# Layer 1 gated-DeltaNet period schedule: reordering projection, prep, convolution taps and norm squares across TensorE, VectorE and ScalarE

A Trainium2 kernel in raw Bass, reviewed for correctness before it was run.

## The reference

~~~python
import jax, jax.numpy as jnp
from jax import lax
import numpy as np
D_MODEL = 1024
BATCH = 1
SEQ = 512
DEPTH = 2
HEAD_DIM = 64
ATTN_HEADS = (D_MODEL // 2) // HEAD_DIM
ATTN_KV_HEADS = ATTN_HEADS // 4
WINDOW = 128
ATTN_BLOCK = 128
ROPE_THETA = 10000.0
CONV_CH = D_MODEL // 2
CONV_WIDTH = 3
Q_W = ATTN_HEADS * HEAD_DIM
KV_W = ATTN_KV_HEADS * HEAD_DIM
EVEN_IN_W = Q_W + 2 * KV_W + 3 * CONV_CH
EVEN_MIX_W = Q_W + CONV_CH
DN_HEAD_DIM = 128
DN_HEADS = D_MODEL // DN_HEAD_DIM
DN_W = DN_HEADS * DN_HEAD_DIM
DN_CONV_WIDTH = 4
DN_CHUNK = 64
ODD_IN_W = 4 * DN_W + 2 * DN_HEADS
D_FF = -(-8 * D_MODEL // (3 * 256)) * 256
EPS = 1e-6
N_EVEN = (DEPTH + 1) // 2
N_ODD = DEPTH // 2
kernel_name = 'hybrid_swa_shortconv_gdn_block'
def rms_norm(x, g):
    xf = x.astype(jnp.float32)
    y = xf * lax.rsqrt(jnp.mean(xf * xf, axis=-1, keepdims=True) + EPS) * g.astype(jnp.float32)
    return y.astype(x.dtype)
def l2_norm(x):
    return x * lax.rsqrt(jnp.sum(x * x, axis=-1, keepdims=True) + EPS)
def rope_tables(seq_len):
    inv_freq = ROPE_THETA ** (-jnp.arange(0, HEAD_DIM, 2, dtype=jnp.float32) / HEAD_DIM)
    ang = jnp.arange(seq_len, dtype=jnp.float32)[:, None] * inv_freq[None, :]
    return jnp.cos(ang), jnp.sin(ang)
def apply_rope(x, cos, sin):
    xf = x.astype(jnp.float32)
    half = HEAD_DIM // 2
    x1, x2 = xf[..., :half], xf[..., half:]
    c, s = cos[None, :, None, :], sin[None, :, None, :]
    return jnp.concatenate([x1 * c - x2 * s, x2 * c + x1 * s], axis=-1).astype(x.dtype)
def causal_depthwise_conv(u, w):
    width, ch = w.shape
    return lax.conv_general_dilated(
        u, w[:, None, :].astype(u.dtype), window_strides=(1,), padding=[(width - 1, 0)],
        dimension_numbers=('NWC', 'WIO', 'NWC'), feature_group_count=ch)
def sliding_window_attention(q, k, v, sinks):
    bsz, t, h, d = q.shape
    kvh = k.shape[2]
    grp = h // kvh
    nb = t // ATTN_BLOCK
    qb = q.reshape(bsz, nb, ATTN_BLOCK, kvh, grp, d)
    def band(z):
        pad = jnp.zeros((bsz, ATTN_BLOCK, kvh, d), z.dtype)
        zp = jnp.concatenate([pad, z], axis=1).reshape(bsz, nb + 1, ATTN_BLOCK, kvh, d)
        return jnp.concatenate([zp[:, :-1], zp[:, 1:]], axis=2)
    kb, vb = band(k), band(v)
    s = jnp.einsum('bnqkgd,bnskd->bnkgqs', qb, kb,
                   preferred_element_type=jnp.float32) * (d ** -0.5)
    blk = jnp.arange(nb)[:, None] * ATTN_BLOCK
    q_pos = blk + jnp.arange(ATTN_BLOCK)[None, :]
    k_pos = blk - ATTN_BLOCK + jnp.arange(2 * ATTN_BLOCK)[None, :]
    diff = q_pos[:, :, None] - k_pos[:, None, :]
    valid = (diff >= 0) & (diff < WINDOW) & (k_pos[:, None, :] >= 0)
    s = jnp.where(valid[None, :, None, None], s, -jnp.inf)
    sink = jnp.broadcast_to(sinks.astype(jnp.float32).reshape(kvh, grp)[None, None, :, :, None, None],
                            s.shape[:-1] + (1,))
    p = jax.nn.softmax(jnp.concatenate([s, sink], axis=-1), axis=-1)[..., :-1]
    o = jnp.einsum('bnkgqs,bnskd->bnqkgd', p.astype(v.dtype), vb)
    return o.reshape(bsz, t, h * d)
def attn_conv_mixer(h, w_in, q_gain, k_gain, sinks, conv_w, w_out, cos, sin):
    bsz, t, _ = h.shape
    proj = h @ w_in
    q, k, v, gate_b, gate_c, xin = jnp.split(
        proj, np.cumsum([Q_W, KV_W, KV_W, CONV_CH, CONV_CH]).tolist(), axis=-1)
    q = apply_rope(rms_norm(q.reshape(bsz, t, ATTN_HEADS, HEAD_DIM), q_gain), cos, sin)
    k = apply_rope(rms_norm(k.reshape(bsz, t, ATTN_KV_HEADS, HEAD_DIM), k_gain), cos, sin)
    v = v.reshape(bsz, t, ATTN_KV_HEADS, HEAD_DIM)
    y_attn = sliding_window_attention(q, k, v, sinks)
    y_conv = gate_b * causal_depthwise_conv(gate_c * xin, conv_w)
    return jnp.concatenate([y_attn, y_conv], axis=-1) @ w_out
def chunk_gated_delta_rule(q, k, v, beta, g):
    bsz, t, h, dk = q.shape
    dv = v.shape[-1]
    n = t // DN_CHUNK
    def chunks(z):
        return z.reshape(bsz, n, DN_CHUNK, h, -1).transpose(0, 1, 3, 2, 4)
    q, k, v = chunks(q), chunks(k), chunks(v)
    beta = chunks(beta[..., None])[..., 0]
    gc = jnp.cumsum(chunks(g[..., None])[..., 0], axis=-1)
    idx = jnp.arange(DN_CHUNK)
    lower = idx[:, None] >= idx[None, :]
    strict = idx[:, None] > idx[None, :]
    gamma = jnp.exp(jnp.where(lower, gc[..., :, None] - gc[..., None, :], -jnp.inf))
    kb = k * beta[..., None]
    a_mat = jnp.where(strict, jnp.einsum('bnhcd,bnhsd->bnhcs', kb, k) * gamma, 0.0)
    m_mat = a_mat + jnp.eye(DN_CHUNK, dtype=a_mat.dtype)
    rhs = jnp.concatenate([v * beta[..., None], kb * jnp.exp(gc)[..., None]], axis=-1)
    sol = lax.linalg.triangular_solve(m_mat, rhs, left_side=True, lower=True, unit_diagonal=True)
    u, w = sol[..., :dv], sol[..., dv:]
    attn_intra = jnp.einsum('bnhcd,bnhsd->bnhcs', q, k) * gamma
    q_dec = q * jnp.exp(gc)[..., None]
    k_dec = k * jnp.exp(gc[..., -1:] - gc)[..., None]
    chunk_decay = jnp.exp(gc[..., -1])
    def step(state, xs):
        qd, kd, u_i, w_i, a_i, dec = xs
        v_new = u_i - jnp.einsum('bhcd,bhde->bhce', w_i, state)
        o = jnp.einsum('bhcd,bhde->bhce', qd, state) + jnp.einsum('bhcs,bhse->bhce', a_i, v_new)
        state = state * dec[..., None, None] + jnp.einsum('bhcd,bhce->bhde', kd, v_new)
        return state, o
    xs = tuple(jnp.moveaxis(z, 1, 0) for z in (q_dec, k_dec, u, w, attn_intra, chunk_decay))
    s0 = jnp.zeros((bsz, h, dk, dv), jnp.float32)
    _, o = lax.scan(step, s0, xs)
    return o.transpose(1, 0, 3, 2, 4).reshape(bsz, t, h, dv)
def gated_deltanet_mixer(h, w_in, conv_w, a_log, dt_bias, o_gain, w_out):
    bsz, t, _ = h.shape
    proj = h @ w_in
    qkv, z, b_logit, a_logit = jnp.split(
        proj, [3 * DN_W, 4 * DN_W, 4 * DN_W + DN_HEADS], axis=-1)
    qkv = jax.nn.silu(causal_depthwise_conv(qkv, conv_w)).astype(jnp.float32)
    q, k, v = jnp.split(qkv, 3, axis=-1)
    q = l2_norm(q.reshape(bsz, t, DN_HEADS, DN_HEAD_DIM)) * (DN_HEAD_DIM ** -0.5)
    k = l2_norm(k.reshape(bsz, t, DN_HEADS, DN_HEAD_DIM))
    v = v.reshape(bsz, t, DN_HEADS, DN_HEAD_DIM)
    beta = jax.nn.sigmoid(b_logit.astype(jnp.float32))
    g = -jnp.exp(a_log.astype(jnp.float32)) * jax.nn.softplus(
        a_logit.astype(jnp.float32) + dt_bias.astype(jnp.float32))
    o = chunk_gated_delta_rule(q, k, v, beta, g)
    zf = z.reshape(bsz, t, DN_HEADS, DN_HEAD_DIM).astype(jnp.float32)
    o = rms_norm(o, o_gain) * jax.nn.silu(zf)
    return o.reshape(bsz, t, DN_W).astype(h.dtype) @ w_out
def swiglu_ffn(h, w_gate_up, w_down):
    gate, up = jnp.split(h @ w_gate_up, 2, axis=-1)
    return (jax.nn.silu(gate) * up) @ w_down
def setup_inputs(seed: int = 0) -> dict:
    key = jax.random.key(seed)
    ks = jax.random.split(key, 20)
    nrm = lambda k_, shape, scale: jax.random.normal(k_, shape, jnp.float32) * scale
    dt = jnp.exp(jax.random.uniform(ks[12], (N_ODD, DN_HEADS), jnp.float32,
                                    np.log(1e-3), np.log(1e-1)))
    return {
        'x': nrm(ks[0], (BATCH, SEQ, D_MODEL), 1.0),
        'even_norm': 1.0 + nrm(ks[1], (N_EVEN, D_MODEL), 0.02),
        'even_w_in': nrm(ks[2], (N_EVEN, D_MODEL, EVEN_IN_W), D_MODEL ** -0.5),
        'even_q_gain': 1.0 + nrm(ks[3], (N_EVEN, HEAD_DIM), 0.02),
        'even_k_gain': 1.0 + nrm(ks[4], (N_EVEN, HEAD_DIM), 0.02),
        'even_sinks': nrm(ks[5], (N_EVEN, ATTN_HEADS), 0.5),
        'even_conv_w': nrm(ks[6], (N_EVEN, CONV_WIDTH, CONV_CH), CONV_WIDTH ** -0.5),
        'even_w_out': nrm(ks[7], (N_EVEN, EVEN_MIX_W, D_MODEL), EVEN_MIX_W ** -0.5),
        'odd_norm': 1.0 + nrm(ks[8], (N_ODD, D_MODEL), 0.02),
        'odd_w_in': nrm(ks[9], (N_ODD, D_MODEL, ODD_IN_W), D_MODEL ** -0.5),
        'odd_conv_w': nrm(ks[10], (N_ODD, DN_CONV_WIDTH, 3 * DN_W), DN_CONV_WIDTH ** -0.5),
        'odd_a_log': jnp.log(jax.random.uniform(ks[11], (N_ODD, DN_HEADS), jnp.float32, 1.0, 16.0)),
        'odd_dt_bias': dt + jnp.log(-jnp.expm1(-dt)),
        'odd_o_gain': 1.0 + nrm(ks[13], (N_ODD, DN_HEAD_DIM), 0.02),
        'odd_w_out': nrm(ks[14], (N_ODD, DN_W, D_MODEL), DN_W ** -0.5),
        'ffn_norm': 1.0 + nrm(ks[15], (DEPTH, D_MODEL), 0.02),
        'ffn_w_gate_up': nrm(ks[16], (DEPTH, D_MODEL, 2 * D_FF), D_MODEL ** -0.5),
        'ffn_w_down': nrm(ks[17], (DEPTH, D_FF, D_MODEL), D_FF ** -0.5),
    }
def reference(x, even_norm, even_w_in, even_q_gain, even_k_gain, even_sinks, even_conv_w,
              even_w_out, odd_norm, odd_w_in, odd_conv_w, odd_a_log, odd_dt_bias, odd_o_gain,
              odd_w_out, ffn_norm, ffn_w_gate_up, ffn_w_down):
    cos, sin = rope_tables(x.shape[1])
    for layer in range(DEPTH):
        i = layer // 2
        if layer % 2 == 0:
            x = x + attn_conv_mixer(rms_norm(x, even_norm[i]), even_w_in[i], even_q_gain[i],
                                    even_k_gain[i], even_sinks[i], even_conv_w[i],
                                    even_w_out[i], cos, sin)
        else:
            x = x + gated_deltanet_mixer(rms_norm(x, odd_norm[i]), odd_w_in[i], odd_conv_w[i],
                                         odd_a_log[i], odd_dt_bias[i], odd_o_gain[i],
                                         odd_w_out[i])
        x = x + swiglu_ffn(rms_norm(x, ffn_norm[layer]), ffn_w_gate_up[layer], ffn_w_down[layer])
    return x
_drawn_inputs = setup_inputs
def setup_inputs(seed=0):
    import zlib
    import numpy as np
    out = dict(_drawn_inputs(seed))
    spreads = {}
    factors = {'even_q_gain': 8.0,
     'even_k_gain': 8.0,
     'even_sinks': 64.0,
     'odd_norm': 4.319,
     'odd_o_gain': 17.691,
     'ffn_norm': 2.963}
    for name, (base, spread) in spreads.items():
        noise = np.random.default_rng([zlib.crc32(name.encode()), seed]).standard_normal(out[name].shape)
        drawn = base * np.exp(spread * noise) if base else spread * noise
        out[name] = __import__('jax').numpy.asarray(drawn.astype(out[name].dtype))
    for name, factor in factors.items():
        out[name] = (out[name] * factor).astype(out[name].dtype)
    return out
~~~

## The kernel before

This version passed the check below.

Parts that the change does not touch are left out, as marked.

~~~python
from contextlib import ExitStack
import numpy as np
import concourse.bass as bass
from concourse import mybir
F32 = mybir.dt.float32
F32R = mybir.dt.float32r
U32 = mybir.dt.uint32
ALU = mybir.AluOpType
ACT = mybir.ActivationFunctionType
AX = mybir.AxisListType
P = 128
T = 512
D = 1024
KT = D // P
HEAD = 64
NB = T // P
FF = 2816
FT = FF // P
FH = FT // 2
UW = P
DN_HEADS = 8
EPS = 1e-6
RING = 4
SLOT = FH * UW
NEG = -1e30
# ... lines 26 to 34 left out
U_END = U_DOWN1 + DOWN_UNITS
# ... lines 36 to 43 left out
K_ONES, K_EPS, K_N = 0, P, P + 1
C_ID, C_UP, C_LOW = 0, P, 2 * P
# ... lines 46 to 52 left out
R_GAIN = 0
R_QG = 32
R_KG = 33
R_SINK = 34
R_CONV0 = 42
R_ALOG = 54
R_DT = 62
R_OG = 70
R_HEAD = 71
R_BA = R_HEAD + 96
R_N = R_BA + 128
H_TAP, H_G, H_GC, H_BETA, H_NBETA, H_N = 0, 12, 16, 20, 24, 28
# ... lines 65 to 70 left out
def trunk(nc, xT, params, kept, consts0, consts1, w_in0, w_out0, w_gu0, w_down0, w_in1, w_out1, w_gu1, w_down1, outT):
    with ExitStack() as ctx:
        def sb(name, shape, dt=F32):
            return ctx.enter_context(nc.sbuf_tensor(name, shape, dt))
        def sem(name):
            return ctx.enter_context(nc.semaphore(name))
# ... lines 77 to 88 left out
        def sb0(name, shape, dt=F32):
            return l0.enter_context(nc.sbuf_tensor(name, shape, dt))
# ... lines 91 to 115 left out
        act_hi = lf.enter_context(nc.sbuf_tensor("act_hi", [P, FT, T], F32R))
        act_lo = lf.enter_context(nc.sbuf_tensor("act_lo", [P, FT, T], F32R))
        gs = lf.enter_context(nc.sbuf_tensor("gs", [P, 2, T], F32))
        us = lf.enter_context(nc.sbuf_tensor("us", [P, 2, T], F32))
# ... lines 120 to 135 left out
        W = sb("W", [P, 2, 2, P])
        WT = sb("WT", [P, 2, P])
        M = sb("M", [P, 2, 2, P])
        MT = sb("MT", [P, 2, 2, P])
        R = sb("R", [P, 2, 2, P])
        V = sb("V", [P, 2, 2, P])
        Y = sb("Y", [P, 2, P])
        XT = sb("XT", [P, 2, NB, P])
        S = sb("S", [P, P])
# ... lines 145 to 149 left out
        HP = sb("HP", [P, DN_HEADS, H_N])
# ... lines 151 to 157 left out
        bank = [ctx.enter_context(nc.psum_tensor(f"bank{i}", [P, T], F32)) for i in range(8)]
# ... lines 159 to 268 left out
        def _(pe):
# ... lines 270 to 278 left out
            def lo_passes(dst, unit0, src_hi, ks, last):
                w = unit_ap(w_lo, unit0)
                for n, k in enumerate(ks):
                    mm = pe.matmul(dst, w[:, k, :], src_hi[:, k, :], start=False,
                                   stop=last and n == len(ks) - 1)
                return mm
            def project(dst, unit0, rounds, ks=range(KT), src_hi=mov_hi, src_lo=mov_lo, first=True,
# ... lines 286 to 370 left out
            def ffn(u_gu, e_gu, u_down, e_down, z, fill, blk0):
                def gate_up(unit0, rounds, e_at, first=False):
                    for t in range(4):
                        if not first:
                            pe.wait_ge(taken, e_at + t + 1)
                        project(bank[t][:], unit0 + t, rounds,
                                each=filled(fill) if first and t == 0 else None)
                        if first and t == 0:
                            sum_squares(z)
                pe.wait_ge(taken, e_gu)
# ... lines 381 to 385 left out
                with pe.Fori(0, 4) as i:
                    for m in range(2):
                        for half in range(2):
                            if half == 0:
                                pe.wait_ge(taken, e_down + m - 1 + 2 * i)
                            part = slice(half * FH, (half + 1) * FH)
                            project(bank[m][:], u_down + 2 * m + half, i, range(FH),
                                    act_hi[:, part, :], act_lo[:, part, :],
                                    first=half == 0, last=half == 1)
            ffn(U_GU0, E_GU0, U_DOWN0, E_DOWN0, 1, 2, 0)
# ... lines 396 to 409 left out
            def gate_cumsum():
                step(pe, gt_vec, 0, "g")
                pe.matmul(bank[6][:, 0:32], upper[1], flat(sm[:, 6]), start=True,
                          stop=True).then_inc(gt_pe.sem, 1)
            def project_quarter(n, j):
                tile, part = divmod(j, 4)
                dst = bank[tile % 2][:]
                if part == 0:
                    if not isinstance(n, int) or n or tile > 1:
                        pe.wait_ge(taken, E_IN1 - 1 + tile + 4 * n)
                    pe.wait_ge(w_hi_ready, U_IN1 + tile + 1 + 4 * n)
                if part < 3:
                    ks = (range(0, 3), range(3, 6), range(6, 8))[part]
                    hi_passes(dst, U_IN1 + tile, mov_hi, mov_lo, ks, first=part == 0,
                              each=(lambda _, k0=ks[0]: pe.wait_ge(lo_ready, 8 * 3 + k0 + len(ks)))
                              if isinstance(n, int) and n == 0 and tile == 0 else None)
                else:
                    pe.wait_ge(w_lo_ready, U_IN1 + tile + 1 + 4 * n)
                    lo_passes(dst, U_IN1 + tile, mov_hi, range(KT), last=True).then_inc(passes, 1)
            def prep_sums(n):
                step(pe, pr_act, n, "sqk")
                step(pe, pr_vec, n - 1, "kdec")
                pe.matmul(bank[5][:], ones, nsq[:, 0, :], start=True, stop=True).then_inc(pr_pe.sem, 1)
                step(pe, pr_vec, n - 1, "bv")
                pe.matmul(bank[4][:], ones, nsq[:, 1, :], start=True, stop=True).then_inc(pr_pe.sem, 1)
            def prep_rows(n, par):
                step(pe, pr_act, n, "lnk")
                for c in range(NB):
                    mm = pe.matmul(bank[4][:, c * P:(c + 1) * P],
                                   hp[:, par, H_G + c:H_G + c + 1].to_broadcast([P, P]), upper[1],
                                   start=True, stop=True)
                mm.then_inc(pr_pe.sem, 1)
            def prep_gram(n, par):
                step(pe, pr_vec, n, "kn")
                for c in range(NB):
                    kc = qkv[:, par, 1, c * P:(c + 1) * P]
                    mm = pe.matmul(bank[5][:, c * P:(c + 1) * P], kc, kc, start=True, stop=True)
                mm.then_inc(pr_pe.sem, 1)
            def prep_turn_a(n):
                step(pe, pr_vec, n, "A3")
                for c in range(NB):
                    mm = pe.transpose(bank[5][:, c * P:(c + 1) * P], nA[:, c, :], ident[1])
                mm.then_inc(pr_pe.sem, 1)
            def prep_qk(n, par):
                step(pe, pr_act, n, "eR")
                step(pe, pr_vec, n, "qn")
                for c in range(NB):
                    mm = pe.matmul(bank[4][:, c * P:(c + 1) * P], qkv[:, par, 1, c * P:(c + 1) * P],
                                   qkv[:, par, 0, c * P:(c + 1) * P], start=True, stop=True)
                mm.then_inc(pr_pe.sem, 1)
            def prep_turn_kv(n, par, part):
                step(pe, pr_vec, n, "WT" if part == 1 else "att")
                dst = bank[5] if part == 1 else bank[4]
                for c in range(NB):
                    mm = pe.transpose(dst[:, c * P:(c + 1) * P], qkv[:, par, part, c * P:(c + 1) * P],
                                      ident[1])
                mm.then_inc(pr_pe.sem, 1)
            def inv_y(n, par, lvl):
                if lvl == 1:
                    step(pe, pr_vec, n, "R")
                    step(pe, iv_vec, n - 1, "M6")
                else:
# ... lines 472 to 506 left out
                if c == 0:
                    step(pe, sc_vec, n - 1, "gain")
                    step(pe, pr_pool, n, "qd")
                step(pe, sc_vec, n, f"vn{c}")
                o = bank[7][:, c * P:(c + 1) * P]
                if c:
                    pe.matmul(o, S[:], qd[:, par, c * P:(c + 1) * P], start=True, stop=False)
                mm = pe.matmul(o, vn[:], attT[:, par, c, :], start=c == 0, stop=True)
                if c < NB - 1:
                    mm = pe.matmul(bank[6][:, 2 * P:3 * P], kdec[:, par, c, :], vn[:], start=True,
                                   stop=True)
                mm.then_inc(sc_pe.sem, 1)
            def scan_sum(n):
                step(pe, sc_act, n, "sq")
                pe.matmul(bank[6][:], ones, osq, start=True, stop=True).then_inc(sc_pe.sem, 1)
            def period(n, par, rounds, proj, prep, inv, scan):
                other = 1 - par
                for j in range(16):
                    if prep and j == 0:
                        prep_sums(n - 1)
                    if proj:
                        project_quarter(n, j)
                        if isinstance(n, int) and n == 0 and j == 5:
                            gate_cumsum()
                    if inv:
                        if j in INV_Y:
                            inv_y(n - 2, par, INV_Y.index(j) + 1)
                        if j in INV_Z:
                            inv_z(n - 2, par, INV_Z.index(j) + 1)
                    if scan:
                        if j in SCAN_K:
                            scan_k(n - 3, other, SCAN_K.index(j) + 1)
                        if j in SCAN_V:
                            scan_v(n - 3, other, SCAN_V.index(j))
                        if j in SCAN_O:
                            scan_o(n - 3, other, SCAN_O.index(j))
                        if j == 13:
                            scan_sum(n - 3)
                    if prep:
                        if j == 3:
                            prep_rows(n - 1, other)
                        if j == 6:
                            prep_gram(n - 1, other)
                        if j == 9:
                            prep_turn_a(n - 1)
                        if j == 12:
                            prep_qk(n - 1, other)
                        if j == 13:
                            prep_turn_kv(n - 1, other, 1)
                        if j == 15:
                            prep_turn_kv(n - 1, other, 2)
            all_periods(pe, period)
            out_project(U_OUT1, E_OUT1, 4, range(KT))
            ffn(U_GU1, E_GU1, U_DOWN1, E_DOWN1, 3, 5, 11)
        @block.vector
        def _(dve):
            def gain_col(z, m):
                return prm[:, bass.ds(R_GAIN + 8 * z + m, 1)]
            def lo_of_x(count, lo, hi, xm, gain):
                dve.wait_ge(hi_ready, count)
                dve.scalar_tensor_tensor(out=lo, in0=xm, scalar=gain, in1=hi.bitcast(F32),
                                         op0=ALU.mult, op1=ALU.subtract).then_inc(lo_ready, 1)
            def fill_from_x(fill, z):
                for m in range(KT):
                    lo_of_x(8 * fill + m + 1, mov_lo[:, m, :], mov_hi[:, m, :], x[:, m, :],
                            gain_col(z, m))
            def fill_from(fill, n, src, k):
                dve.wait_ge(hi_ready, 8 * fill + n + 1)
# ... lines 575 to 592 left out
            def head_rope(n):
# ... lines 594 to 599 left out
                dve.tensor_tensor(qk[:, n, :], rope_c[:, n % 2, :], rope_s[:],
                                  ALU.add).then_inc(hd_rope.sem, 1)
            def take_conv(n):
                grp, r = divmod(n - 6, 6)
# ... lines 604 to 619 left out
            def conv_taps(c):
                dve.wait_ge(cc_tap, c + 1)
                t = c % 2
                for j in (1, 2):
                    if j == 2:
                        step(dve, cc_vec, c, "tap1")
                    dve.scalar_tensor_tensor(out=conv0[:, t, :], in0=cx[:, t, j:j + T],
                                             scalar=prm[:, R_CONV0 + 3 * c + j:R_CONV0 + 3 * c + j + 1],
                                             in1=conv0[:, t, :], op0=ALU.mult,
                                             op1=ALU.add).then_inc(cc_vec.sem, 1)
            def softmax_max(n):
                b, g = divmod(n, 2)
# ... lines 632 to 645 left out
                dve.tensor_tensor(sgap[:, r, :], prm[:, R_SINK + 4 * g:R_SINK + 4 * g + 4], nmx[:, r, :],
                                  ALU.add).then_inc(sm_max.sem, 1)
            def softmax_den(n):
                r = n % 2
                step(dve, sm_exp, n, "sink")
                dve.tensor_tensor(den2[:, r, :], den[:, r, :], esink[:, r, :],
                                  ALU.add).then_inc(sm_den.sem, 1)
                step(dve, sm_den, n, "sum")
                dve.reciprocal(rden[:, r, :], den2[:, r, :]).then_inc(sm_den.sem, 1)
# ... lines 655 to 682 left out
            def residual(xm, src, npass):
                dve.wait_ge(passes, npass)
                dve.tensor_tensor(xm, src, xm, ALU.add).then_inc(taken, 1)
            def out_project(u0, z, fill):
                for m in range(KT):
# ... lines 688 to 744 left out
            step(dve, gt_act, 0, "ebeta")
            gate(dve.tensor_scalar(sm[:, 1], sm[:, 0], 1.0, None, ALU.add))
            after_gate("plus1")
            gate(dve.reciprocal(sm[:, 2], sm[:, 1]))
# ... lines 749 to 751 left out
            gate(dve.tensor_scalar(HP[:, :, H_NBETA:H_NBETA + NB], by_head, -1.0, None, ALU.mult))
            gate(dve.tensor_tensor(sm[:, 3], bt[:, :, 8:16], over_chunks(prm[:, R_DT:R_DT + 8]), ALU.add))
            after_gate("z")
            gate(dve.scalar_tensor_tensor(out=sm[:, 4], in0=sm[:, 3], scalar=-1.0, in1=sm[:, 3],
# ... lines 756 to 758 left out
            after_gate("relu")
            gate(dve.tensor_tensor(sm[:, 1], sm[:, 7], sm[:, 5], ALU.add))
            after_gate("softplus")
            gate(dve.scalar_tensor_tensor(out=sm[:, 6], in0=sm[:, 1], scalar=-1.0,
                                          in1=over_chunks(esum[:]), op0=ALU.mult, op1=ALU.mult))
            after_gate("g")
            gate(dve.tensor_copy(HP[:, :, H_G:H_G + NB], sm[:, 6].rearrange("p c h -> p h c")))
            step(dve, gt_pe, 0, "cum")
            gate(dve.tensor_copy(HP[:, :, H_GC:H_GC + NB],
                                 bank[6][:, 0:32].rearrange("p (c h) -> p h c", h=8)))
            after_gate("gc_h")
            def take(n, tile):
                dve.wait_ge(passes, U_IN1 + tile + 1 + 4 * n)
                src = bank[tile % 2][:]
                if tile < 3:
                    step(dve, taps, n - 1, ("q3", "k3", "v3")[tile])
                    if isinstance(n, int) and n == 0:
                        dve.wait_ge(zeroed, 3)
                    dst = u[:, tile, 3:T + 3]
                else:
                    dst = dno[:, bass.ds(n, 1), :].rearrange("p a n -> p (a n)")
                dve.tensor_tensor(dst, src, rstd[:], ALU.mult).then_inc(taken, 1)
            def conv_taps1(n, par, part):
                step(dve, tap0, n, "qkv"[part])
                for j in range(1, 4):
                    if j > 1:
                        step(dve, taps, n, "qkv"[part] + str(j - 1))
                    dve.scalar_tensor_tensor(out=qkv[:, par, part, :], in0=u[:, part, j:j + T],
                                             scalar=hp[:, par, H_TAP + 4 * part + j:H_TAP + 4 * part + j + 1],
                                             in1=qkv[:, par, part, :], op0=ALU.mult,
                                             op1=ALU.add).then_inc(taps.sem, 1)
            def prep(ins):
                ins.then_inc(pr_vec.sem, 1)
            def prep_norms(n, par):
                step(dve, pr_act, n, "rsk")
                prep(dve.tensor_tensor(qkv[:, par, 1, :], qkv[:, par, 1, :], nrs[:, 1, :], ALU.mult))
                prep(dve.scalar_tensor_tensor(out=qkv[:, par, 0, :], in0=qkv[:, par, 0, :],
                                              scalar=float(P) ** -0.5, in1=nrs[:, 0, :], op0=ALU.mult,
                                              op1=ALU.mult))
            def prep_gaps(n, par):
                step(dve, pr_pe, n, "rows")
                step(dve, pr_vec, n - 1, "kdec")
                step(dve, pr_pool, n - 1, "gamU")
                for c in range(NB):
                    prep(dve.tensor_scalar(gam[:, c, :], bank[4][:, c * P:(c + 1) * P],
                                           hp[:, par, H_GC + c:H_GC + c + 1], None, ALU.subtract))
                step(dve, pr_vec, n, "d3")
                prep(dve.scalar_tensor_tensor(out=gam[:], in0=gam[:], scalar=-1.0, in1=gam[:],
                                              op0=ALU.mult, op1=ALU.min))
            def prep_a(n, par):
                step(dve, pr_pe, n, "gram")
                step(dve, pr_pool, n, "gamL")
                step(dve, pr_pe, n - 1, "turnA")
                for c in range(NB):
                    prep(dve.scalar_tensor_tensor(out=nA[:, c, :], in0=bank[5][:, c * P:(c + 1) * P],
                                                  scalar=hp[:, par, H_NBETA + c:H_NBETA + c + 1],
                                                  in1=gamL[:, c, :], op0=ALU.mult, op1=ALU.mult))
            def diag(lvl):
                return over_chunks(c_(C1_DIAG + P * (lvl - 1), 1), 2)
            def prep_att(n, par):
                step(dve, sc_pe, n - 2, "o3")
                step(dve, pr_pe, n, "qk")
                step(dve, pr_pool, n, "gamU")
                prep(dve.tensor_tensor(attT[:, par], chunks(bank[4][:]), gamU[:], ALU.mult))
            def prep_w(n, par):
                step(dve, pr_pe, n, "turnA")
                aT = bank[5][:].rearrange("p (q two n) -> p q two n", two=2, n=P)
                a = nA[:].rearrange("p (q two) n -> p q two n", two=2)
                prep(dve.tensor_tensor(W[:, par], aT[:, :, 0], a[:, :, 1], ALU.add))
                prep(dve.tensor_tensor(WT[:], aT[:, :, 1], a[:, :, 0], ALU.add))
                step(dve, pr_vec, n, "WT")
                prep(dve.tensor_tensor(M[:, par], WT[:], over_chunks(c_(C1_PAIR, 1), 2), ALU.mult))
                step(dve, pr_vec, n, "m")
                prep(dve.tensor_tensor(M[:, par], M[:, par], over_chunks(ident[1], 2), ALU.add))
                step(dve, pr_vec, n, "M")
                prep(dve.tensor_tensor(R[:, par], M[:, par], diag(1), ALU.mult))
            def prep_kv(n, par):
                step(dve, pr_pe, n, "turnK")
                step(dve, pr_act, n, "gam")
                prep(dve.tensor_tensor(kdec[:, par], chunks(bank[5][:]),
                                       gam[:, :, P - 1:P].to_broadcast([P, NB, P]), ALU.mult))
                step(dve, pr_pe, n, "turnV")
                prep(dve.tensor_tensor(bv[:, par], chunks(bank[4][:]),
                                       along(hp[:, par, H_BETA:H_BETA + NB]), ALU.mult))
                prep(dve.tensor_copy(decb[:, par, :], chunks(eR[:])[:, :, P - 1]))
                prep(dve.tensor_copy(betab[:, par, :], hp[:, par, H_NBETA:H_NBETA + NB]))
            def inv(ins):
                ins.then_inc(iv_vec.sem, 1)
# ... lines 847 to 850 left out
            def inv_x(n, par, lvl):
                xt = XT[:, par].rearrange("p (q two) n -> p q two n", two=2)
                step(dve, iv_pe, n, f"Z{lvl}")
                inv(dve.tensor_tensor(M[:, par], pairs(bank[2][:, 2 * P:]), M[:, par], ALU.add))
                step(dve, iv_vec, n, f"M{lvl}")
                if lvl < 6:
# ... lines 857 to 861 left out
                if lvl == 1:
                    step(dve, pr_pool, n, "V")
                inv(dve.tensor_tensor(MT[:, par], pairs(bank[3][:, 0:2 * P]), MT[:, par], ALU.add))
                step(dve, iv_vec, n, f"T{lvl}")
                if lvl < 6:
# ... lines 867 to 871 left out
            def scan_r(n, par, c):
                step(dve, sc_pe, n, f"k{c}")
                step(dve, sc_pe, n, f"v{c - 1}")
                step(dve, pr_vec, n, "beta")
                scan(dve.scalar_tensor_tensor(out=R1[:], in0=bank[6][:, 0:P],
                                              scalar=betab[:, par, c:c + 1], in1=bv[:, par, c, :],
                                              op0=ALU.mult, op1=ALU.add))
            def scan_vn(n, par, c):
                step(dve, sc_pe, n, f"v{c}")
                step(dve, sc_pe, n - 1 if c == 0 else n, "o3" if c == 0 else f"o{c - 1}")
                scan(dve.tensor_copy(vn[:], bank[6][:, P:2 * P]))
            def scan_s(n, par, c):
# ... lines 884 to 886 left out
                else:
                    scan(dve.scalar_tensor_tensor(out=S[:], in0=S[:], scalar=decb[:, par, c:c + 1],
                                                  in1=bank[6][:, 2 * P:3 * P], op0=ALU.mult,
                                                  op1=ALU.add))
            def scan_gain(n):
                step(dve, sc_act, n, "sq")
                step(dve, silu, n + 1, "z")
                step(dve, sc_vec, n - 1, "out")
                z = dno[:, bass.ds(n, 1), :].rearrange("p a n -> p (a n)")
# ... lines 896 to 902 left out
            def period(n, par, rounds, proj_, prep_, inv, scan_):
                other = 1 - par
                if proj_:
                    step(dve, taps, n - 2, "v3")
                    step(dve, pr_vec, n - 2, "beta")
                    dve.tensor_copy(hp[:, par, :], HP[:, bass.ds(n, 1), :].rearrange("p a n -> p (a n)")
                                    ).then_inc(fetched, 1)
                for j in range(16):
                    if inv:
                        if j in INV_Y:
                            inv_y(n - 2, par, INV_Y.index(j) + 1)
                        if j in INV_Z:
                            inv_x(n - 2, par, INV_Z.index(j) + 1)
                    if scan_:
                        if j in SCAN_K:
                            scan_r(n - 3, other, SCAN_K.index(j) + 1)
                        if j in SCAN_V:
                            scan_vn(n - 3, other, SCAN_V.index(j))
                        if j in SCAN_O and j != SCAN_O[3]:
                            scan_s(n - 3, other, SCAN_O.index(j))
                        if j == 12:
                            scan_gain(n - 3)
                    if proj_ and j % 4 == 3:
                        take(n, j // 4)
                    if proj_ and j in (4, 8, 12):
                        conv_taps1(n, par, j // 4 - 1)
                    if prep_:
                        if j == 3:
                            prep_norms(n - 1, other)
                        if j == 4:
                            prep_gaps(n - 1, other)
                        if j == 8:
                            prep_a(n - 1, other)
                        if j == 10:
                            prep_w(n - 1, other)
                        if j == 13:
                            prep_att(n - 1, other)
                if prep_:
                    prep_kv(n - 1, other)
                if scan_:
                    scan_out(n - 3)
                for k in {8: range(6), 9: (6,), 10: (7,)}.get(n if isinstance(n, int) else 0, ()):
                    fill_from(4, k, dno, k)
            all_periods(dve, period)
            out_project(U_OUT1, 3, 5)
            ffn(U_GU1, E_GU1, U_DOWN1, E_DOWN1, 3, 11, None, None)
        @block.scalar
        def _(act):
            def exp_table():
                act.preload_act_table_set("natural_log_exp_and_others")
            def silu_table():
                act.preload_act_table_set("silu_and_others")
            act.dma_start(prm[:], params).then_inc(prm_loaded, 16)
            for j in range(4):
                act.dma_start(flat(x[:, 2 * j:2 * j + 2, :]), xT[:, 2 * T * j:2 * T * (j + 1)]
                              ).then_inc(x_loaded[j], 16)
            act.dma_start(kpt[:], kept).then_inc(kept_loaded, 16)
            act.dma_start(cst0[:], consts0).then_inc(cst_loaded, 16)
            exp_table()
            def split(unit0, rounds=0):
                act.wait_ge(unit_loaded[unit0 % RING], 16 * (unit0 // RING + 1) + 16 * rounds)
                if not (isinstance(rounds, int) and unit0 + RING * rounds < 2):
                    act.wait_ge(passes, unit0 - 1 + RING * rounds)
                n = unit_tiles(unit0) * UW
# ... lines 967 to 1025 left out
            for n in range(18):
# ... lines 1027 to 1036 left out
                if 8 <= n < 16:
                    softmax_exp(n - 8)
                if n >= 12 and (n - 11) % 2 == 1:
                    b = (n - 12) // 2
                    act.wait_ge(pv_done, 2 * b + 2)
# ... lines 1042 to 1104 left out
            act.activation(esum[:], prm[:, R_ALOG:R_ALOG + 8], ACT.Exp).then_inc(gt_act.sem, 1)
            step(act, gt_vec, 0, "copied")
            act.activation(sm[:, 0], bt[:, :, 0:8], ACT.Exp, scale=-1.0).then_inc(gt_act.sem, 1)
            step(act, gt_vec, 0, "nabs")
            act.activation(sm[:, 5], sm[:, 4], ACT.Exp).then_inc(gt_act.sem, 1)
            step(act, gt_act, 0, "eabs")
            act.activation(sm[:, 5], sm[:, 5], ACT.Ln, bias=1.0).then_inc(gt_act.sem, 1)
            def first_tap1(n, par, part):
                act.wait_ge(fetched, n + 1)
                act.wait_ge(taken, E_IN1 + part + 1 + 4 * n)
                step(act, pr_pe, n - 2, "turnV")
                step(act, pr_pool, n - 2, "qd")
                act.activation(qkv[:, par, part, :], u[:, part, 0:T], ACT.Copy,
                               scale=hp[:, par, H_TAP + 4 * part:H_TAP + 4 * part + 1]
                               ).then_inc(tap0.sem, 1)
            def prep(ins):
                ins.then_inc(pr_act.sem, 1)
            def prep_squares(n, par):
                step(act, silu, n, "v")
                step(act, pr_pe, n - 1, "sumk")
                for part in range(2):
                    prep(act.activation(nsq[:, part, :], qkv[:, par, part, :], ACT.Square))
            def prep_norms(n):
                step(act, pr_vec, n - 1, "qn")
                for part, name in ((0, "q"), (1, "k")):
                    step(act, pr_pe, n, "sum" + name)
                    prep(act.activation(nrs[:, part, :], bank[5 - part][:], ACT.Ln, bias=eps_col))
                    step(act, pr_act, n, "ln" + name)
                    prep(act.activation(nrs[:, part, :], nrs[:, part, :], ACT.Exp, scale=-0.5))
            def prep_decays(n):
                step(act, pr_vec, n, "d3")
                step(act, pr_pool, n - 1, "qd")
                step(act, pr_vec, n - 1, "dec")
                prep(act.activation(eR[:], bank[4][:], ACT.Exp))
                step(act, pr_vec, n, "gap")
                prep(act.activation(flat(gam[:]), flat(gam[:]), ACT.Exp))
            def scan_square(n):
                step(act, sc_pe, n, "o3")
                step(act, sc_pe, n - 1, "sum")
                act.activation(osq, bank[7][:], ACT.Square).then_inc(sc_act.sem, 1)
            def scan_norm(n):
                step(act, sc_pe, n, "sum")
                step(act, sc_vec, n - 1, "out")
                act.activation(ors[:], bank[6][:], ACT.Ln, bias=eps_col,
                               scale=1.0 / P).then_inc(sc_act.sem, 1)
                step(act, sc_act, n, "log")
                act.activation(ors[:], ors[:], ACT.Exp, scale=-0.5).then_inc(sc_act.sem, 1)
            def period(n, par, rounds, proj_, prep_, inv, scan_):
                other = 1 - par
                if prep_:
                    prep_squares(n - 1, other)
                    prep_norms(n - 1)
                if proj_:
                    split(U_IN1 + 2, n)
                    first_tap1(n, par, 0)
                if prep_:
                    prep_decays(n - 1)
                if proj_:
                    split(U_IN1 + 3, n)
                    first_tap1(n, par, 1)
                if proj_:
                    split(U_IN1 + 4, n)
                    first_tap1(n, par, 2)
                if scan_:
                    scan_square(n - 3)
                    scan_norm(n - 3)
                if proj_ or prep_:
                    silu_table()
                    if isinstance(n, int) and n == 0:
                        act.nop().then_inc(silu.sem, 1)
                    else:
                        act.wait_ge(taken, E_IN1 + 4 * n)
                        z = dno[:, bass.ds(n - 1, 1), :].rearrange("p a n -> p (a n)")
                        act.activation(z, z, ACT.Silu).then_inc(silu.sem, 1)
                    if proj_:
                        for part, name in enumerate("qkv"):
                            step(act, taps, n, name + "3")
                            act.activation(qkv[:, par, part, :], qkv[:, par, part, :],
                                           ACT.Silu).then_inc(silu.sem, 1)
                        split(U_IN1 + 5, n)
                    exp_table()
                for k in {8: range(6), 9: (6,), 10: (7,)}.get(n if isinstance(n, int) else 0, ()):
                    act.wait_ge(passes, U_OUT1)
                    step(act, sc_vec, k, "out")
                    fill_from(dno, k)
            all_periods(act, period)
            out_project(U_OUT1, E_OUT1, 3)
            ffn(U_GU1, E_GU1, U_DOWN1, E_DOWN1, 11, None)
            act.wait_ge(out_done, 16 * KT)
        @block.gpsimd
        def _(pool):
            def add_squares(z):
                many(pool, norm_sum, z)
                pool.memset(sqsum[:], 0.0).then_inc(added.sem, 1)
            def add_square(z, m, m_abs):
                pool.wait_ge(squared, 8 * z + m_abs + 1)
                pool.wait_ge(added.sem, 9 * z + 1 + m_abs)
                pool.tensor_tensor(sqsum[:], sqsum[:], sq[:, m % 2, :], ALU.add).then_inc(added.sem, 1)
            def split(unit0, rounds=0):
                pool.wait_ge(w_hi_ready, unit0 + 1 + RING * rounds)
# ... lines 1205 to 1264 left out
            def prep_masks(n):
                step(pool, pr_act, n, "gam")
                step(pool, pr_vec, n - 1, "att")
                prep(pool.tensor_tensor(gamL[:], gam[:], over_chunks(lower[1]), ALU.mult))
                step(pool, pr_pool, n, "gamL")
                prep(pool.tensor_tensor(gamU[:], gam[:], over_chunks(upper[1]), ALU.mult))
            def prep_mt(n, par):
                step(pool, pr_vec, n, "W")
                step(pool, iv_vec, n - 2, "XA")
                prep(pool.tensor_tensor(MT[:, par], W[:, par], over_chunks(c_(C1_PAIR, 1), 2), ALU.mult))
                step(pool, pr_pool, n, "m")
                prep(pool.tensor_tensor(MT[:, par], MT[:, par], over_chunks(ident[1], 2), ALU.add))
                step(pool, pr_pool, n, "MT")
                prep(pool.tensor_tensor(V[:, par], MT[:, par], over_chunks(c_(C1_DIAG, 1), 2), ALU.mult))
            def prep_decayed(n, par):
                step(pool, pr_vec, n, "qn")
                step(pool, pr_act, n, "eR")
                step(pool, sc_pe, n - 2, "o3")
                prep(pool.tensor_tensor(kd[:, par, :], qkv[:, par, 1, :], eR[:], ALU.mult))
                prep(pool.tensor_tensor(qd[:, par, :], qkv[:, par, 0, :], eR[:], ALU.mult))
            def period(n, par, rounds, proj_, prep_, inv, scan_):
                other = 1 - par
                if proj_:
                    split(U_IN1 + 2, n)
                if prep_:
                    prep_masks(n - 1)
                if proj_:
                    split(U_IN1 + 3, n)
                if prep_:
                    prep_mt(n - 1, other)
                if proj_:
                    split(U_IN1 + 4, n)
                if prep_:
                    prep_decayed(n - 1, other)
                if proj_:
                    split(U_IN1 + 5, n)
            all_periods(pool, period)
# ... lines 1302 to 1305 left out
MIX_ORDER = [4, 5, 6, 7, 0, 1, 2, 3]
INV_Y = (0, 2, 5, 8, 10, 13)
INV_Z = (1, 4, 7, 9, 12, 15)
SCAN_V = (0, 4, 7, 10)
SCAN_O = (1, 5, 8, 11)
SCAN_K = (3, 6, 9)
# ... lines 1312 to 1359 left out
def kernel(**inputs):
# ... lines 1361 to 1382 left out
    params = np.concatenate([
        cols(a["even_norm"][0]), cols(a["ffn_norm"][0]), cols(a["odd_norm"][0]), cols(a["ffn_norm"][1]),
        np.tile(a["even_q_gain"][0], 2)[:, None], np.tile(a["even_k_gain"][0], 2)[:, None],
# ... lines 1386 to 1403 left out
    for name, v in arrays.items():
        arrays[name] = np.ascontiguousarray(v)
        aps.append(nc.dram_tensor(name, v.shape, F32, kind="ExternalInput").ap())
    outT = nc.dram_tensor("outT", (KT, P, T), F32, kind="ExternalOutput").ap()
# ... lines 1408 to 1411 left out
~~~

## The change

The change tightens the software pipeline of the DeltaNet layer. TensorE issues each projection quarter before the norm sums, so dense work comes first, and it turns V one slot earlier. VectorE spreads the three convolution taps of a part over three slots and pulls `prep_a` and `prep_kv` forward. ScalarE squares q and k as soon as their SiLU is done, one period earlier, so the next period opens directly with the norm sums.

~~~diff
--- before.py
+++ after.py
@@ -521,12 +521,12 @@
                 pe.matmul(bank[6][:], ones, osq, start=True, stop=True).then_inc(sc_pe.sem, 1)
             def period(n, par, rounds, proj, prep, inv, scan):
                 other = 1 - par
                 for j in range(16):
+                    if proj:
+                        project_quarter(n, j)
                     if prep and j == 0:
                         prep_sums(n - 1)
-                    if proj:
-                        project_quarter(n, j)
                         if isinstance(n, int) and n == 0 and j == 5:
                             gate_cumsum()
                     if inv:
                         if j in INV_Y:
@@ -552,9 +552,9 @@
                         if j == 12:
                             prep_qk(n - 1, other)
                         if j == 13:
                             prep_turn_kv(n - 1, other, 1)
-                        if j == 15:
+                        if j == 14:
                             prep_turn_kv(n - 1, other, 2)
             all_periods(pe, period)
             out_project(U_OUT1, E_OUT1, 4, range(KT))
             ffn(U_GU1, E_GU1, U_DOWN1, E_DOWN1, 3, 5, 11)
@@ -777,17 +777,17 @@
                     dst = u[:, tile, 3:T + 3]
                 else:
                     dst = dno[:, bass.ds(n, 1), :].rearrange("p a n -> p (a n)")
                 dve.tensor_tensor(dst, src, rstd[:], ALU.mult).then_inc(taken, 1)
-            def conv_taps1(n, par, part):
-                step(dve, tap0, n, "qkv"[part])
-                for j in range(1, 4):
-                    if j > 1:
-                        step(dve, taps, n, "qkv"[part] + str(j - 1))
-                    dve.scalar_tensor_tensor(out=qkv[:, par, part, :], in0=u[:, part, j:j + T],
-                                             scalar=hp[:, par, H_TAP + 4 * part + j:H_TAP + 4 * part + j + 1],
-                                             in1=qkv[:, par, part, :], op0=ALU.mult,
-                                             op1=ALU.add).then_inc(taps.sem, 1)
+            def conv_tap(n, par, part, j):
+                if j == 1:
+                    step(dve, tap0, n, "qkv"[part])
+                else:
+                    step(dve, taps, n, "qkv"[part] + str(j - 1))
+                dve.scalar_tensor_tensor(out=qkv[:, par, part, :], in0=u[:, part, j:j + T],
+                                         scalar=hp[:, par, H_TAP + 4 * part + j:H_TAP + 4 * part + j + 1],
+                                         in1=qkv[:, par, part, :], op0=ALU.mult,
+                                         op1=ALU.add).then_inc(taps.sem, 1)
             def prep(ins):
                 ins.then_inc(pr_vec.sem, 1)
             def prep_norms(n, par):
                 step(dve, pr_act, n, "rsk")
@@ -921,25 +921,25 @@
                         if j in SCAN_O and j != SCAN_O[3]:
                             scan_s(n - 3, other, SCAN_O.index(j))
                         if j == 12:
                             scan_gain(n - 3)
-                    if proj_ and j % 4 == 3:
-                        take(n, j // 4)
-                    if proj_ and j in (4, 8, 12):
-                        conv_taps1(n, par, j // 4 - 1)
                     if prep_:
                         if j == 3:
                             prep_norms(n - 1, other)
                         if j == 4:
                             prep_gaps(n - 1, other)
-                        if j == 8:
+                        if j == 7:
                             prep_a(n - 1, other)
                         if j == 10:
                             prep_w(n - 1, other)
                         if j == 13:
                             prep_att(n - 1, other)
-                if prep_:
-                    prep_kv(n - 1, other)
+                        if j == 15:
+                            prep_kv(n - 1, other)
+                    if proj_ and j % 4 == 3:
+                        take(n, j // 4)
+                    elif proj_ and j >= 4:
+                        conv_tap(n, par, j // 4 - 1, j % 4 + 1)
                 if scan_:
                     scan_out(n - 3)
                 for k in {8: range(6), 9: (6,), 10: (7,)}.get(n if isinstance(n, int) else 0, ()):
                     fill_from(4, k, dno, k)
@@ -1119,14 +1119,13 @@
                                ).then_inc(tap0.sem, 1)
             def prep(ins):
                 ins.then_inc(pr_act.sem, 1)
             def prep_squares(n, par):
-                step(act, silu, n, "v")
-                step(act, pr_pe, n - 1, "sumk")
+                step(act, silu, n, "k")
+                step(act, pr_vec, n - 1, "qn")
                 for part in range(2):
                     prep(act.activation(nsq[:, part, :], qkv[:, par, part, :], ACT.Square))
             def prep_norms(n):
-                step(act, pr_vec, n - 1, "qn")
                 for part, name in ((0, "q"), (1, "k")):
                     step(act, pr_pe, n, "sum" + name)
                     prep(act.activation(nrs[:, part, :], bank[5 - part][:], ACT.Ln, bias=eps_col))
                     step(act, pr_act, n, "ln" + name)
@@ -1151,9 +1150,8 @@
                 act.activation(ors[:], ors[:], ACT.Exp, scale=-0.5).then_inc(sc_act.sem, 1)
             def period(n, par, rounds, proj_, prep_, inv, scan_):
                 other = 1 - par
                 if prep_:
-                    prep_squares(n - 1, other)
                     prep_norms(n - 1)
                 if proj_:
                     split(U_IN1 + 2, n)
                     first_tap1(n, par, 0)
@@ -1180,8 +1178,10 @@
                         for part, name in enumerate("qkv"):
                             step(act, taps, n, name + "3")
                             act.activation(qkv[:, par, part, :], qkv[:, par, part, :],
                                            ACT.Silu).then_inc(silu.sem, 1)
+                            if name == "k":
+                                prep_squares(n, par)
                         split(U_IN1 + 5, n)
                     exp_table()
                 for k in {8: range(6), 9: (6,), 10: (7,)}.get(n if isinstance(n, int) else 0, ()):
                     act.wait_ge(passes, U_OUT1)
~~~

## The check

The check is the build for the chip, then a run in the instruction-level simulator with its race detector on. The run must end, and the outputs must be finite and agree with the reference within bounds. The ways it can end:

A. it passes
B. a data race: two accesses to the same memory (SBUF, PSUM or DRAM) that nothing orders, a PSUM bank conflict among them
C. a semaphore race: a wait that different increments can meet, or an increment or clear that is not ordered with a wait and can change what the wait sees
D. deadlock or hang: instructions wait on each other for ever, whether the build finds the cycle, the simulator stops, or the run times out
E. NaN or inf turns up in an output or on the way
F. wrong values: finite, but they differ from the reference by more than the check allows
G. a read of memory that was never written or still holds another tile's data, or an access out of bounds
H. the build refuses the kernel: no space, an operand or instruction that the hardware rules do not allow, or a check of the builder such as low-precision accumulation
I. the chip stops the program with an error

## The review, before the run

**Place that deserves the least trust: the head of the TensorE slot loop.** After the change it reads:

`if proj:` / `project_quarter(n, j)` / `if prep and j == 0:` / `prep_sums(n - 1)` / `if isinstance(n, int) and n == 0 and j == 5:` / `gate_cumsum()`

The last `if` kept its indentation while the block above it was swapped. It used to belong to `if proj:` and now belongs to `if prep and j == 0:`. Its own condition asks for `j == 5`, so no trip satisfies both. `gate_cumsum()` is never emitted, for any n, whatever `prep` is in period 0.

What depends on it:
- `gate_cumsum` holds the matmul of `upper[1]` with `sm[:, 6]` into `bank[6][:, 0:32]`, with `.then_inc(gt_pe.sem, 1)`. It is the only increment of `gt_pe` in the code shown. The old code called it once, so the count goes from 1 to 0.
- VectorE executes `step(dve, gt_pe, 0, "cum")` before copying `bank[6][:, 0:32]` into `H_GC`. This stands before `all_periods(dve, period)`. It needs one increment and gets none.

The rest stops behind it:
- VectorE never reaches its period 0, so `fetched` stays 0 and no `take(0, ...)` increments `taken`.
- TensorE runs tiles 0 and 1 (j = 0..7). At j = 8, tile 2, it waits `taken >= E_IN1 - 1 + 2`, that is `E_IN1 + 1`, which `take(0, 0)` would supply.
- ScalarE finishes its gate exponentials and stops in `first_tap1(0, ...)` at `act.wait_ge(fetched, n + 1)`.
- GpSimd runs out of units to split, since its waits follow ScalarE's `w_hi_ready`.

No engine can release another. The stale `bank[6]` data is never read, because the wait stands in front of the copy. Layer 0 and the gate steps before "cum" are unchanged, so nothing new can fail earlier.

**The other moved pieces, checked as if the gate were present:**
- `conv_tap`: j = 4,5,6 / 8,9,10 / 12,13,14 give parts 0, 1, 2 with taps 1, 2, 3. j = 7, 11, 15 go to `take`. That is nine increments of `taps` per period in the old order, and each tap still waits for the one before.
- `prep_squares(n, par)` in period n: the order on `pr_act` stays squares, norms, decays per head, since squares of n follow decays of n-1. The wait on silu "k" follows its own increment.
- Reuse of `nsq`: "qn" of n-1 on VectorE comes after "rsk", which comes after "sumk", so both sums have read it. Heads 0 to 7 each get squares in their projecting period, so the drain period finds head 7 ready.
- `prep_norms` lost its "qn" wait, but the squares earlier on the same engine took it, so `nrs` is still protected.
- Banks 4 and 5 in `prep_sums`: the waits on "kdec" and "bv" of n-1 remain. Projection uses banks 0 and 1, so the swap itself makes no bank conflict.
- `prep_a` at j = 7 before `take(n, 1)`: it needs gram (TensorE j = 6) and gamL, whose chain is gap at VectorE j = 4, then ScalarE after `take(n, 0)` at j = 3. No cycle.
- `prep_kv` at j = 15 before `take(n, 3)`: turnK and turnV are issued at TensorE j = 13 and 14. turnV waits for "att", issued at VectorE j = 13. No cycle.
- Shapes, dtypes, allocations and arithmetic are unchanged, so the build has no new operand to refuse.

The missing increment decides the result. It is a plain unmet wait: no competing increments meet it, and no values come out to compare.

Chances: A 2%, B 1%, C 1%, D 93%, E 0.5%, F 1%, G 0.5%, H 1%, I 0%.

Forecast: D.

## The result

The version deadlocked.

~~~text
DeadlockException: Deadlock detected!
simulate(): machine quiescent with 18 timeline(s) still parked — deadlock:
  core 0 I-1871: parked on SemWait { wait: SyncWait { sync_type: semaphore, id: 116, ant_name: Some("taken"), wait_mode: sem_ge_imm, wait_value: Some(79), wait_reg: None }, receive_overhead_ns: 12 }
  core 0 I-4635: parked on SemWait { wait: SyncWait { sync_type: semaphore, id: 153, ant_name: Some("gt_pe"), wait_mode: sem_ge_imm, wait_value: Some(2), wait_reg: None }, receive_overhead_ns: 7 }
  core 0 I-4637: parked on DeviceAcquire { device: Engine { engine: DVE, component: WAIT_STAGE }, role: OTHER, parts: DeviceParts { mask: 65535, mode: 0 } }
  core 0 I-4639: parked on DeviceAcquire { device: Engine { engine: DVE, component: WAIT_STAGE }, role: OTHER, parts: DeviceParts { mask: 65535, mode: 0 } }
  core 0 I-6781: parked on SemWait { wait: SyncWait { sync_type: semaphore, id: 157, ant_name: Some("fetched"), wait_mode: sem_ge_imm, wait_value: Some(1), wait_reg: None }, receive_overhead_ns: 4 }
  core 0 I-7839: parked on SemWait { wait: SyncWait { sync_type: semaphore, id: 111, ant_name: Some("w_hi_ready"), wait_mode: sem_ge_imm, wait_value: Some(90), wait_reg: None }, receive_overhead_ns: 35 }
  core 0 I-7841: parked on DeviceAcquire { device: Engine { engine: Pool, component: WAIT_STAGE }, role: OTHER, parts: DeviceParts { mask: 65535, mode: 0 } }
  core 0 I-7843: parked on DeviceAcquire { device: Engine { engine: Pool, component: WAIT_STAGE }, role: OTHER, parts: DeviceParts { mask: 65535, mode: 0 } }
  core 0 I-7845: parked on DeviceAcquire { device: Engine { engine: Pool, component: WAIT_STAGE }, role: OTHER, parts: DeviceParts { mask: 65535, mode: 0 } }
  core 0 I-7847: parked on DeviceAcquire { device: Engine { engine: Pool, component: WAIT_STAGE }, role: OTHER, parts: DeviceParts { mask: 65535, mode: 0 } }
  core 0 I-7849: parked on DeviceAcquire { device: Engine { engine: Pool, component: WAIT_STAGE }, role: OTHER, parts: DeviceParts { mask: 65535, mode: 0 } }
  core 0 I-7851: parked on DeviceAcquire { device: Engine { engine: Pool, component: WAIT_STAGE }, role: OTHER, parts: DeviceParts { mask: 65535, mode: 0 } }
  core 0 I-7853: parked on DeviceAcquire { device: Engine { engine: Pool, component: WAIT_STAGE }, role: OTHER, parts: DeviceParts { mask: 65535, mode: 0 } }
  core 0 I-7855: parked on DeviceAcquire { device: Engine { engine: Pool, component: WAIT_STAGE }, role: OTHER, parts: DeviceParts { mask: 65535, mode: 0 } }
  core 0 I-8229: parked on SemWait {
~~~

## The repair

A later version passed the same check. Against the failing version:

~~~diff
--- before.py
+++ after.py
@@ -518,22 +518,22 @@
                 mm.then_inc(sc_pe.sem, 1)
             def scan_sum(n):
                 step(pe, sc_act, n, "sq")
                 pe.matmul(bank[6][:], ones, osq, start=True, stop=True).then_inc(sc_pe.sem, 1)
             def period(n, par, rounds, proj, prep, inv, scan):
                 other = 1 - par
                 for j in range(16):
                     if proj:
                         project_quarter(n, j)
+                        if isinstance(n, int) and n == 0 and j == 5:
+                            gate_cumsum()
                     if prep and j == 0:
                         prep_sums(n - 1)
-                        if isinstance(n, int) and n == 0 and j == 5:
-                            gate_cumsum()
                     if inv:
                         if j in INV_Y:
                             inv_y(n - 2, par, INV_Y.index(j) + 1)
                         if j in INV_Z:
                             inv_z(n - 2, par, INV_Z.index(j) + 1)
                     if scan:
                         if j in SCAN_K:
                             scan_k(n - 3, other, SCAN_K.index(j) + 1)
                         if j in SCAN_V:
~~~

## Why

**The fault.** The new TensorE `period` moved the call of `project_quarter(n, j)` above `if prep and j == 0:`. It left these two lines where they stood:

`if isinstance(n, int) and n == 0 and j == 5:`
`gate_cumsum()`

Their indentation used to put them under `if proj:`. After the swap the same indentation puts them under `if prep and j == 0:`. The outer test asks for j equal to 0 and the inner test for j equal to 5, so no trip passes both. Python builds the program without the call and reports nothing.

**What is lost.** `gate_cumsum` waits for the gate values, issues the matmul of `upper[1]` with `sm[:, 6]` into `bank[6][:, 0:32]`, and ends with `.then_inc(gt_pe.sem, 1)`. The old code emitted it once, in period 0 at j = 5. The new code emits it zero times.

**How the message comes about, in code order.**

VectorE executes `step(dve, gt_pe, 0, "cum")` before `all_periods(dve, period)`. The tool shows a wait on `gt_pe` for value 2. The matmul in `gate_cumsum` is the only supplier shown. The value 2 suggests one earlier increment in lines left out, with the missing one as the second. VectorE parks there, and the two DVE entries on `WAIT_STAGE` fit instructions queued behind it.

The copy into `hp` that increments `fetched`, and `take(0, 0)` at j = 3, both lie after that wait in VectorE's order. Neither runs.

TensorE needs no `taken` for tiles 0 and 1 in period 0, so it passes j = 0 to 7. At j = 8 it opens tile 2 and waits for `E_IN1 - 1 + tile + 4 * n`, which is `E_IN1 + 1`. The tool shows `taken` at 79. If layer 0 takes 18 input tiles, 8 output, 44 gate/up and 8 down, then `E_IN1` is 78 and the numbers agree. The constants themselves are left out.

ScalarE issues `split(U_IN1 + 2, n)` and then stops in `first_tap1` at `act.wait_ge(fetched, n + 1)`. That is the printed wait on `fetched` for 1. Its `split(U_IN1 + 3, n)` comes later, so GpSimd waits for a `w_hi_ready` count that never comes. The printed 90 equals `U_IN1 + 4` if layer 0 uses 18 + 8 + 44 + 16 = 86 units.

So this is not a cycle of waits. TensorE, ScalarE and GpSimd all wait, directly or in turn, for VectorE, and VectorE waits for an instruction that is not in the program.

**The repair.** It moves the two lines back under `if proj:`, after `project_quarter(n, j)`. Period 0 then emits `gate_cumsum()` at j = 5, before TensorE's wait at j = 8. VectorE gets its increment and proceeds. This is a cure: the cumulative-sum matmul itself returns, along with its signal. Silencing the check by dropping the wait would have let VectorE copy `bank[6]` without the sum.

The repair touches nothing else. `project_quarter` before `prep_sums`, the turn of V at j = 14, `prep_a` at j = 7, `prep_kv` at j = 15, the spread `conv_tap` and the earlier `prep_squares` all remain in a version that passed, so they have no part in the failure.

**Not settled.** The printed list breaks off before all 18 parked timelines are shown. The instruction numbers are not tied to source lines, and the semaphores' actual values are not printed.

## On a chip

A chip would hang too: the program lacks the matmul whose increment the wait on `gt_pe` needs, and the Trainium skill's page Debugging Trainium Hangs names unsatisfiable semaphore waits as a cause of kernel hangs, reported when the execution timeout runs out. This rests on the code and that page; no chip run is shown.

## The review in hindsight

The review was right about both cause and letter. The deciding step was to read the unchanged context lines of the TensorE hunk under their new parent: "so no trip satisfies both". It then followed the missing increment to VectorE's wait, and from there to `taken`, `fetched` and `w_hi_ready`. The tool prints waits on those same four semaphores.

One number was stated too firmly. The review says the wait "needs one increment and gets none", while the tool shows a wait value of 2. An earlier increment would have to come from lines left out, so the safe wording was "one increment short". The conclusion does not change.

The checks of the moved pieces came out well: the repaired version keeps all of them and passes.

## What to carry to other kernels

When a diff swaps two blocks in Python code that generates instructions, re-read the unchanged lines after them: equal indentation can give them a new parent, and an emission can vanish without an error. For each semaphore, count the increments actually emitted under the new conditions, trip by trip, and compare them with every wait. In a deadlock report with many parked engines, look for the wait whose supplier is absent from the program; the other waits may only follow from it.
